# A change to a kernel

A Trainium2 kernel in Tile. Each change is traced through the code before it is run; then its result is given, and at the end why.

## The inputs

From the reference program:

~~~python
D_MODEL = 1024
BATCH = 1
SEQ = 512
DEPTH = 2
GRID_W = 64
CTX_LEN = 256
HEAD_DIM = 64
N_SLOTS = D_MODEL // HEAD_DIM
CONV_CH = D_MODEL // 2
CONV_W = 3
NA_HEADS = N_SLOTS // 2
NA_ROWS = 8
NA_COLS = 16
SWA_HEADS = N_SLOTS // 2
SWA_KV_HEADS = max(1, SWA_HEADS // 4)
SWA_WINDOW = 128
BLOCK = 128
DIFF_HEADS = N_SLOTS // 4
D_FF = 256 * math.ceil(8 * D_MODEL / 3 / 256)
N_EXPERTS = 8
TOP_K = 2
D_FF_EXPERT = D_FF // 2
ROPE_THETA = 10000.0
EPS = 1e-6
NEG = -1e30
N_EVEN = (DEPTH + 1) // 2
N_ODD = DEPTH // 2
NA_W = NA_HEADS * HEAD_DIM
EV_Q = 3 * CONV_CH + NA_W
EV_KV = 2 * NA_W
EV_OUT = CONV_CH + NA_W
C_Q = SWA_HEADS * HEAD_DIM
C_KV = SWA_KV_HEADS * HEAD_DIM
D_QK = DIFF_HEADS * 2 * HEAD_DIM
D_V = DIFF_HEADS * 2 * HEAD_DIM
OD_Q = C_Q + D_QK
OD_KV = 2 * C_KV + D_QK + D_V
OD_OUT = C_Q + D_V
kernel_name = 'hybrid_dit_conv_na_swa_diff_moe'
~~~

The reference program's inputs, by name, type and shape:

~~~text
x: float32 [1, 512, 1024]
c: float32 [1, 1024]
ctx: float32 [1, 256, 1024]
c_ctx: float32 [1024]
ada_w: float32 [2, 1024, 6144]
ada_b: float32 [2, 6144]
norm1_g: float32 [2, 1024]
norm2_g: float32 [2, 1024]
ev_w_in: float32 [1, 1024, 3072]
ev_conv_w: float32 [1, 3, 512]
ev_q_g: float32 [1, 64]
ev_k_g: float32 [1, 64]
ev_rpb: float32 [1, 8, 15, 31]
ev_w_out: float32 [1, 1024, 1024]
ffn_w1: float32 [1, 1024, 2816]
ffn_w3: float32 [1, 1024, 2816]
ffn_w2: float32 [1, 2816, 1024]
od_w_in: float32 [1, 1024, 2304]
od_cq_g: float32 [1, 64]
od_ck_g: float32 [1, 64]
od_sink: float32 [1, 8]
od_dq_g: float32 [1, 64]
od_dk_g: float32 [1, 64]
od_lam_q1: float32 [1, 64]
od_lam_k1: float32 [1, 64]
od_lam_q2: float32 [1, 64]
od_lam_k2: float32 [1, 64]
od_subln_g: float32 [1, 128]
od_w_out: float32 [1, 1024, 1024]
moe_router: float32 [1, 1024, 8]
moe_w1: float32 [1, 8, 1024, 1408]
moe_w3: float32 [1, 8, 1024, 1408]
moe_w2: float32 [1, 8, 1408, 1024]
~~~

## The kernel

This version passes the check below. Parts that the changes do not touch are left out, as marked.

~~~python
import math
from contextlib import ExitStack
from itertools import islice
import numpy as np
import concourse.bass as bass
import concourse.tile as tile
from concourse import mybir
from concourse.masks import make_identity
F32 = mybir.dt.float32
F16 = mybir.dt.float16
BF = mybir.dt.bfloat16
I32 = mybir.dt.int32
# ... lines 13 to 15 left out
PSUM = bass.MemoryType.PSUM
DRAM = bass.MemoryType.DRAM
D = 1024
KD = 8
NL = 512
NCX = 256
NT = NL + NCX
GW = 64
# ... lines 24 to 43 left out
ADV = 16
# ... lines 45 to 53 left out
PARTS = [(0, 4, 0), (4, 2, 1), (0, 2, 0), (2, 2, 0)]
# ... lines 55 to 60 left out
def _m1(w):
    k, n = w.shape
    return w.reshape(k // 128, 128, n // 128, 128).transpose(2, 1, 0, 3)
def _pairs(t):
    n, p, k, c = t.shape
    return np.ascontiguousarray(t.reshape(n // 2, 2, p, k, c).transpose(0, 2, 1, 3, 4)).reshape(n // 2, p, 2 * k * c)
def _m2(w, half=True):
# ... lines 68 to 72 left out
def _halves(w):
    k, n = w.shape
    t = w.reshape(k // 128, 128, 2, n // 2).transpose(2, 1, 0, 3)
    return np.ascontiguousarray(t).reshape(2, 128, -1)
# ... lines 77 to 91 left out
def rope_np():
    t = np.arange(NL)
    pos = np.stack([t // GW, t % GW], -1).astype(np.float32)
    inv = np.float32(10000.0) ** (-np.arange(16, dtype=np.float32) / np.float32(16))
    ang = pos[:, :, None] * inv
# ... lines 97 to 101 left out
def layouts(i):
    f = lambda n: np.asarray(i[n])
    perm = _perm()
    A = {}
# ... lines 106 to 108 left out
    A['w_ada'] = _pairs(_m1(aw[0])[ao[:2 * ADV]])
    rows = np.concatenate([aw[0].T.reshape(48, 128, D)[ao[2 * ADV:]], aw[1].T.reshape(48, 128, D)[ao]], 0)
    A['w_adr'] = np.ascontiguousarray(rows.reshape(-1, 2, 128, D).transpose(0, 2, 1, 3)).reshape(-1, 128, 2 * D)
    A['crow'] = np.ascontiguousarray(np.broadcast_to(np.concatenate([f('c')[0], f('c_ctx')])[None], (128, 2 * D)))
    ev = f('ev_w_in')[0]
    t = _m1(ev[:, :1536])
# ... lines 115 to 117 left out
    A['w_cv'] = _pairs(t[o])
    A['w_qkv'] = np.concatenate([_m2(ev[:, 1536 + 512 * j:2048 + 512 * j]) for j in range(3)], 0)
    A['w_evo'] = _halves(f('ev_w_out')[0])
    t1, t3 = _m1(f('ffn_w1')[0]), _m1(f('ffn_w3')[0])
    A['w_f13'] = _pairs(np.stack([t1, t3], 1).reshape(44, 128, 8, 128))
    A['w_f2'] = _halves(f('ffn_w2')[0])
    od = f('od_w_in')[0]
    A['w_cq'] = _m2(od[:, 0:512])
    A['w_ckv'] = _m2(od[:, 1024:1280], False)
# ... lines 127 to 133 stand in the diff
    A['w_m2'] = np.concatenate([_w2(mw2[e]) for e in range(NE)], 0)
    A['w_rt'] = np.ascontiguousarray(f('moe_router')[0].reshape(8, 128, 8).transpose(1, 0, 2)).reshape(128, 64)
    cols = [_col(f('ada_b')[0]), _col(f('ada_b')[1]), _col(f('norm1_g')[0]), _col(f('norm1_g')[1]),
            _col(f('norm2_g')[0]), _col(f('norm2_g')[1]), _col(f('c')[0]), _col(f('c_ctx')),
            f('ev_conv_w')[0].reshape(3, 4, 128).transpose(2, 1, 0).reshape(128, 12)]
    A['cols'] = np.ascontiguousarray(np.concatenate(cols, 1))
    rows = [f('ev_q_g')[0], f('ev_k_g')[0], f('od_cq_g')[0], f('od_ck_g')[0], f('od_dq_g')[0], f('od_dk_g')[0],
            f('od_lam_q1')[0], f('od_lam_k1')[0], f('od_lam_q2')[0], f('od_lam_k2')[0], f('od_subln_g')[0],
            f('od_sink')[0]]
    A['rows'] = np.ascontiguousarray(np.broadcast_to(np.concatenate(rows)[None], (128, 64 * 10 + 128 + 8)))
# ... lines 144 to 172 left out
class Stream:
    def __init__(self, nc, pool, blocks, ns, nb, ls):
        self.nc, self.pool, self.blocks = nc, pool, blocks
        self.ns, self.nb, self.ls = ns, nb, ls
        self.pos = self.nload = self.nsplit = 0
# ... lines 178 to 196 left out
    def slot(self, i, kind, cols):
# ... lines 198 to 200 left out
        if where not in ('base', 'pool'):
            assert last < (self.nsplit if kind == 'st' else self.pos), (kind, i, last)
# ... lines 203 to 215 left out
    def split_to(self, j):
        nc = self.nc
        while self.nsplit < min(j, len(self.blocks)):
            i = self.nsplit
            self.load_to(i + 1)
            key, ap, cols = self.blocks[i]
            st = self.st.pop(i)
            if key[0] == 'adr':
                self.hl[i] = self.raw(key, st)
                self.nsplit += 1
                self.load_to(i + 1 + self.depth())
                continue
            if key in self.kept:
                hi, lo = (self.kept[key].tile([128, cols], F16, name=f"wk{i}_{z}") for z in range(2))
            else:
                hi, lo = self.slot(i, 'hl', cols)
            w = cols // (4 if key in self.fine else 1)
            for c in range(0, cols, w):
                x, h, l = (z[:, c:c + w] for z in (st, hi, lo))
                nc.scalar.activation(h, x, AF.Copy, scale=self.scale)
                nc.vector.scalar_tensor_tensor(out=l, in0=x, scalar=SW, in1=h, op0=OP.mult, op1=OP.subtract)
            self.hl[i] = (hi, lo)
            self.nsplit += 1
            self.load_to(i + 1 + self.depth())
    def get(self, key):
        while self.blocks[self.pos][0][0] == 'adr':
            self.split_to(self.pos + 1)
            self.hl.pop(self.pos)
            self.pos += 1
        i = self.pos
        assert self.blocks[i][0] == key, (self.blocks[i][0], key)
        j, n = i + 1, self.ls
        while n > 0 and j < len(self.blocks):
            n -= self.blocks[j][0][0] != 'adr'
            j += 1
        self.split_to(j)
        self.pos += 1
        return self.hl.pop(i)
# ... lines 254 to 261 left out
class K:
    def __init__(self, tc, A, dbg=None, stop=None):
        self.tc, self.nc, self.A, self.dbg, self.stop = tc, tc.nc, A, dbg or {}, stop
# ... lines 265 to 267 left out
    def rs_of(self, pool, ss, n, dim, tag):
# ... lines 269 to 276 left out
        for _ in range(3):
            if n <= 2:
                for i in range(n):
                    c = slice(i, i + 1)
# ... lines 281 to 286 left out
    def mm1(self, ps, wh, wl, k, ah, al, segs, first, last, kk=None):
        mm = self.nc.tensor.matmul
        kk = k if kk is None else kk
        for p, (w, a) in enumerate(((wh, ah), (wh, al), (wl, ah))):
            for s0, sn in segs:
                mm(ps[:, s0:s0 + sn], w[:, k, :], a[:, kk, s0:s0 + sn], start=first and p == 0, stop=last and p == 2)
    def mm2(self, ps, wh, wl, k, ah, al, kk, t0, first, last):
        mm = self.nc.tensor.matmul
        mm(ps, ah[:, kk, t0:t0 + 128], wh[:, k, :], start=first, stop=False)
        mm(ps, ah[:, kk, t0:t0 + 128], wl[:, k, :], start=False, stop=False)
        mm(ps, al[:, kk, t0:t0 + 128], wh[:, k, :], start=False, stop=last)
    def ada_block(self, l, b, pspool, tag, bufs=2):
        nc = self.nc
        wh, wl = self.S.get(('ada', l, b))
        wh = wh.rearrange("p (j k c) -> p j k c", j=2, k=8)
        wl = wl.rearrange("p (j k c) -> p j k c", j=2, k=8)
        ps = pspool.tile([128, 2, 4], F32, name=f"adaps{l}_{b}", tag=tag, bufs=bufs)
        for j in range(2):
            for k in range(8):
                nc.tensor.matmul(ps[:, j, :], wh[:, j, k, :], self.sT[:, k, :], start=k == 0, stop=False)
                nc.tensor.matmul(ps[:, j, 0:2], wl[:, j, k, :], self.sT[:, k, 0:2], start=False, stop=k == 7)
        red = self.small.tile([128, 2, 2], F32, name="adared", tag="adared", bufs=2)
        nc.vector.tensor_reduce(out=red, in_=ps.rearrange("p j (h t) -> p j t h", h=2), axis=AX.X, op=OP.add)
        self.ada_use(l, b, red, 2, DESC)
    def ada_raw(self, key, st):
        nc = self.nc
        _, l, b = key
        nt = 1 if l and b >= 8 else 2
        red = self.small.tile([128, 2, 2], F32, name="adred", tag="adred", bufs=4)
        for j in range(2):
            for t in range(nt):
# ... lines 318 to 320 left out
        self.ada_use(l, b, red, nt, 1.0)
    def ada_use(self, l, b, red, nt, sc):
# ... lines 323 to 326 left out
        for j, cc in enumerate((c0, c1)):
            nc.vector.scalar_tensor_tensor(out=mod[:, cc, 0:nt], in0=red[:, j, 0:nt], scalar=sc,
                                           in1=self.adab[l][:, cc:cc + 1].broadcast_to([128, nt]), op0=OP.mult, op1=OP.add)
        which, k = c0 // 8, c0 % 8
        if which in (1, 4):
            i = 2 * l + (which == 4)
            g = self.g16[i]
            nc.vector.tensor_scalar(self.nA[i][:, k, 0:nt], mod[:, c0, 0:nt], 1.0, g[:, k:k + 1], op0=OP.add, op1=OP.mult)
            nc.vector.tensor_scalar(self.nB[i][:, k, 0:nt], mod[:, c1, 0:nt], SA, None, op0=OP.mult)
        elif which in (2, 5):
            i = 2 * l + (which == 5)
            nc.vector.tensor_scalar(self.gate[i][:, k:k + 2, 0:nt], mod[:, c0:c1 + 1, 0:nt], DESC, None, op0=OP.mult)
# ... lines 339 to 341 left out
    def norm_steps(self, i, part, src, ss, a, npool, pspool, pstag, natural=False, inplace=False, n_out=None, bufs=2,
                   afb=3, aftag="af", afw=512, n16=None):
        nc = self.nc
        t0, nt, mc = PARTS[part]
        w = nt * 128
        if len(ss.shape) == 3:
            ss = self.ssq_sum(npool, ss, part)
        rs = self.rs_of(self.small, ss, nt, D, f"nrm{nt}")
        n = src if inplace else npool.tile([128, nt, D], F32, name=f"n{i}_{part}", tag=f"n{min(part, 2)}")
        cw = D // 2 if n16 is not None else D
        for c in range(0, D, cw):
            for t in range(nt):
# ... lines 354 to 359 left out
        if n_out is not None:
            for t in range(nt):
# ... lines 362 to 364 left out
        for k in range(KD):
            yield
            ps = pspool.tile([128, 512], F32, name=f"nps{i}_{k}", tag=pstag, bufs=bufs)
            for t in range(nt):
                nc.tensor.transpose(ps[:, t * 128:(t + 1) * 128], n[:, t0 + t if inplace else t, k * 128:(k + 1) * 128],
                                    self.ident)
# ... lines 371 to 382 left out
        if n16 is not None:
            yield
            for c in range(0, D, 512):
                for t in range(nt):
# ... lines 387 to 393 left out
    def resid(self, dt, part, ps, gi, pool, pspool, tag, bufs=2, ssq=None):
        nc = self.nc
        t0, nt, mc = PARTS[part]
        w = nt * 128
        g = self.gate[gi]
        y = pool.tile([128, 512 if part < 2 else 256], F32, name=f"yT{gi}_{dt}_{part}", tag="yT", bufs=3)
        nc.scalar.activation(y[:, 0:w], ps[:, 0:w], AF.Copy, scale=g[:, dt, mc:mc + 1])
        tp = pspool.tile([128, 512], F32, name=f"ytp{gi}_{dt}_{part}", tag=tag, bufs=bufs)
        for t in range(nt):
            nc.tensor.transpose(tp[:, t * 128:(t + 1) * 128], y[:, t * 128:(t + 1) * 128], self.ident)
        hs = self.h[:, t0:t0 + nt, dt * 128:(dt + 1) * 128]
        nc.vector.tensor_tensor(out=hs, in0=hs, in1=tp[:, 0:w].rearrange("p (t c) -> p t c", t=nt), op=OP.add)
        if ssq is not None and dt in SSQ:
            c, c0 = SSQ[dt]
            for t in range(t0, t0 + nt):
                self.sumsq(pool, self.h, ssq[:, t, c:c + 1], t, c0 * 128, (dt + 1) * 128)
    def gate_send(self, gi, pool, pspool, tag, bufs=2):
# ... lines 411 to 421 stand in the diff
        v = self.gd[gi].rearrange("a c -> (a c)")
        src = bass.AP(tensor=v.tensor, offset=v.offset + 512 * half, ap=[[0, 128], [D, 2], [1, 512]])
        self.nc.sync.dma_start(out=g, in_=src)
        return g
    def resid_rows(self, t, half, ps, g, pool, ssq, tag="yT", bufs=2):
        V = self.nc.vector
        c = slice(512 * half, 512 * half + 512)
        y = pool.tile([128, 512], F32, name=f"yg{t}_{half}", tag=tag, bufs=bufs)
        V.tensor_tensor(out=y, in0=ps, in1=g[:, t // 4, :], op=OP.mult)
        V.tensor_tensor(out=self.h[:, t, c], in0=self.h[:, t, c], in1=y, op=OP.add)
        self.sumsq(pool, self.h, ssq[:, t, half:half + 1], t, 512 * half, 512 * half + 512)
    def ssq_sum(self, pool, ssq, part):
        t0, nt, mc = PARTS[part]
        ss = self.small.tile([128, nt], F32, name="sst", tag=f"sst{nt}", bufs=2)
        self.nc.vector.tensor_reduce(out=ss, in_=ssq[:, t0:t0 + nt, :], axis=AX.X, op=OP.add)
        return ss
    def blocks(self):
        A, o = self.A, []
        def add(key, name, i):
            ap = A[name][i]
            o.append((key, ap, ap.shape[-1]))
        def dyn(key, name, s, j):
            w = A[name].rearrange("(e j) p c -> e j p c", e=NE)
            o.append((key, lambda: w[bass.ds(self.eid[s], 1), j].rearrange("x p c -> (x p) c"), w.shape[-1]))
# ... lines 446 to 460 left out
        def rows(key, name, half, k0, n):
            o.append((key, A[name][half][:, 512 * k0:512 * (k0 + n)], 512 * n))
        for j in range(4):
            rows(('evo', j), 'w_evo', j // 2, 4 * (j % 2), 4)
# ... lines 465 to 471 left out
        for j in range(12):
            rows(('f2', j), 'w_f2', j // 6, sum(F2K[:j % 6]), F2K[j % 6])
            if j % 2 == 0:
                ada(*rest[n])
                n += 1
        assert n == len(rest)
        for nm in ('cq', 'ckv', 'dq', 'dk', 'dv'):
# ... lines 479 to 485 stand in the diff
                f(('m13', s, j), 'w_m13', s, j)
            for j in range(8):
                f(('m2', s, j), 'w_m2', s, j)
        return o
    def setup(self, ctx):
        nc, tc, A = self.nc, self.tc, self.A
        self.cpool = ctx.enter_context(tc.tile_pool(name="cpool", bufs=1))
        self.small = ctx.enter_context(tc.tile_pool(name="small", bufs=1))
        self.wpool = ctx.enter_context(tc.tile_pool(name="wpool", bufs=1))
        self.big = ctx.enter_context(tc.tile_pool(name="big", bufs=1))
        self.dram = ctx.enter_context(tc.tile_pool(name="dram", bufs=1, space=DRAM))
        self.S = Stream(nc, self.wpool, self.blocks(), 2, 4, 2)
        self.S.fine = FINE
        self.S.raw = self.ada_raw
# ... lines 500 to 508 left out
        self.ident = cp.tile([128, 128], F32, name="ident")
        make_identity(nc, self.ident)
# ... lines 511 to 513 left out
        self.gd = {}
# ... lines 515 to 522 left out
        self.gate = [cp.tile([128, 8, 2], F32, name=f"gate{i}") for i in range(4)]
# ... lines 524 to 530 left out
    def late_consts(self):
        nc, A, cp = self.nc, self.A, self.cpool
        self.rows = cp.tile([128, 776], F32, name="rows")
        nc.sync.dma_start(out=self.rows, in_=A['rows'])
# ... lines 535 to 537 left out
        nc.vector.tensor_scalar(self.gq, self.rows[:, 0:64], 0.125, None, op0=OP.mult)
        self.gk = self.rows[:, 64:128]
    def qk_raw(self, ps, nh, rawp, name, bufs=6, sqb=2):
# ... lines 541 to 543 left out
        nc.scalar.activation(raw, ps, AF.Copy, scale=DESC)
# ... lines 545 to 547 left out
    def q_stack(self, pool, y, parity):
# ... lines 549 to 554 left out
        else:
            base = qs.rearrange("p (x d) -> p x d", d=64)
            def ap(off, gs):
                t = base[:, off:off + 1, :]
                pat = [list(z) for z in t.ap]
                return bass.AP(tensor=t.tensor, offset=t.offset, ap=[pat[0], [gs * 64, 2], [128, 4], pat[-1]])
# ... lines 561 to 573 left out
    def transp16(self, pspool, tag, srcs, dst, eng, bufs=2):
        nc = self.nc
        n = len(srcs)
        tp = pspool.tile([128, n, 128], F16, name="tp16", tag=tag, bufs=bufs)
        for j, s in enumerate(srcs):
            nc.tensor.transpose(tp[:, j, :], s, self.id16)
        nc.any.tensor_copy(dst, tp)
# ... lines 581 to 586 left out
    def layer0_qkv(self, a, Qs, Ks, Kl, V9):
        nc, tc = self.nc, self.tc
        ah, al = a[:, 0], a[:, 1]
        with ExitStack() as c:
            pp = c.enter_context(tc.tile_pool(name="pqkv", bufs=1, space=PSUM))
            def weights(j):
                return [z.rearrange("p (k c) -> p k c", k=4) for z in self.S.get(('qkv', j))]
            psq = []
            with tc.tile_pool(name="np0", bufs=1) as npool:
                self.S.extend(npool, *SX0, 9)
                self.S.ls = LS0
                ss = self.small.tile([128, 6], F32, name="ss0")
# ... lines 599 to 608 left out
                steps = [self.norm_steps(0, part, self.x0, ss[:, t0:t0 + nt], a, npool, pp, "tp", inplace=True, bufs=3, afb=2)
                         for part, (t0, nt, _) in enumerate(PARTS[0:2])]
# ... lines 611 to 613 left out
                def gemm(k, t):
                    if k == 0:
                        tag, n = ("g", 5) if t < 5 else ("tp", 3)
                        psq.append(pp.tile([128, 512], F32, name=f"psq{t}", tag=tag, bufs=n))
                    self.mm2(psq[t], wq[k // 4][0], wq[k // 4][1], k % 4, ah, al, k, t * 128, k == 0, k == 7)
                for k in range(KD + 1):
                    if k < KD:
                        self.ada_block(0, k, pp, "tp", 3)
# ... lines 622 to 628 left out
                for k in range(KD):
# ... lines 630 to 633 left out
            rp = c.enter_context(tc.tile_pool(name="rp", bufs=1))
            pend = []
            def proc(kind, t, raw, rs):
# ... lines 637 to 643 left out
                sl = slice(t * 128, (t + 1) * 128)
                if kind == 'q':
                    qs = self.q_stack(rp, y, 'alt')
                    pend.append(lambda: self.transp16(pp, "tp", [qs[:, j * 128:(j + 1) * 128] for j in range(8)],
                                                      Qs[:, :, sl], 'v', 3))
                else:
                    ks, kl = self.k_stack(rp, y, 8)
                    kf, lf = ks.rearrange("p h s d -> p (h s d)"), kl.rearrange("p h d -> p (h d)")
                    def go():
                        self.transp16(pp, "tp", [kf[:, j * 128:(j + 1) * 128] for j in range(8)], Ks[:, :, sl], 'v', 3)
                        self.transp16(pp, "tp", [lf[:, j * 128:(j + 1) * 128] for j in range(4)], Kl[:, :, sl], 's', 3)
# ... lines 655 to 659 left out
            for gi, kind in enumerate("qkv"):
                if gi:
                    w = [weights(2 * gi + j) for j in range(2)]
                cur = []
                for t in range(6):
                    if gi:
                        ps = pp.tile([128, 512], F32, name=f"ps{kind}{t}", tag="g", bufs=5)
                        for k in range(KD):
                            self.mm2(ps, w[k // 4][0], w[k // 4][1], k % 4, ah, al, k, t * 128, k == 0, k == 7)
# ... lines 669 to 695 left out
    def paired(self, a, b):
# ... lines 697 to 700 left out
        for k, x in order:
            left[k, x[3]] = left.get((k, x[3]), 0) + 1
# ... lines 703 to 721 left out
    def na_attention(self, Qs, Ks, Kl, V9, yT, ap, pp):
        nc = self.nc
        A = self.A
# ... lines 725 to 737 left out
        def products(u):
# ... lines 739 to 743 left out
            u['S'] = ps = pp.tile([128, 512], F32, name=f"S{q}_{h}", tag="S", bufs=3)
            qs = slice(q * 128, q * 128 + 128)
            def keys(t):
# ... lines 747 to 751 left out
                return bass.AP(tensor=v.tensor, offset=v.offset, ap=pat)
# ... lines 753 to 782 left out
        def transp(u):
            flush()
            P = u.pop('P')
            tp = pp.tile([128, 512], F32, name="PT", tag="PT", bufs=2)
            for c in range(4):
                nc.tensor.transpose(tp[:, c * 128:(c + 1) * 128], P[:, c * 128:(c + 1) * 128], self.ident)
            hi = ap.tile([128, 4, 128], F16, name="Phi", tag="Phi", bufs=3)
            lo = ap.tile([128, 4, 128], F16, name="Plo", tag="Plo", bufs=3)
            tv = tp.rearrange("p (c q) -> p c q", c=4)
            nc.scalar.activation(hi, tv, AF.Copy)
            nc.vector.tensor_tensor(out=lo, in0=tv, in1=hi, op=OP.subtract)
            u['PT'] = hi, lo
# ... lines 795 to 801 left out
        def pv(u):
            q = u['q']
            hi, lo = u.pop('PT')
# ... lines 805 to 817 left out
            if h % 4 == 3:
# ... lines 819 to 830 left out
                def fin():
                    tp = pp.tile([128, 2, 2, 128], F16, name="oT", tag="PT", bufs=2)
                    for s in range(2):
                        for b in range(2):
                            nc.tensor.transpose(tp[:, s, b, :], o16[:, s, b * 128:(b + 1) * 128], self.id16)
                    nc.vector.tensor_copy(yT[:, :, 4 + 2 * g:6 + 2 * g, q * 128:(q + 1) * 128], tp)
                pend.append([0, fin])
            return 0.35
        yield from self.attention(units, [scores, transp, pv], NLAG)
        flush(0)
    def conv_gemm(self, a, yT, cp, pp):
# ... lines 842 to 844 left out
        def block():
            j = nblk[0]
            wh, wl = self.S.get(('cv', j))
            for b in range(8 + 2 * j, min(10 + 2 * j, ADV)):
                post.append(lambda b=b: self.ada_block(0, b, pp, "PT"))
            nblk[0] += 1
            return wh.rearrange("p (j k c) -> p j k c", j=2, k=8), wl.rearrange("p (j k c) -> p j k c", j=2, k=8)
        post = []
        def gemm(w, j):
            ps = pp.tile([128, 1024], F32, name="cvps", tag="G", bufs=1)
            for k in range(KD):
                self.mm1(ps, w[0][:, j], w[1][:, j], k, ah, al, CHUNKS, k == 0, k == 7)
                yield 0.98
# ... lines 858 to 860 left out
        for c in range(0, 4, 2):
            ys = []
            for ci in range(2):
                w = block()
                ps = yield from gemm(w, 0)
                gc = cp.tile([128, NT], F32, name="gc", tag="gc", bufs=1)
                nc.scalar.activation(gc, ps[:, 0:NT], AF.Copy, scale=DESC)
                ps = yield from gemm(w, 1)
                z = cp.tile([128, NT], F32, name="z", tag="z", bufs=1)
                nc.vector.scalar_tensor_tensor(out=z, in0=ps[:, 0:NT], scalar=DESC, in1=gc, op0=OP.mult, op1=OP.mult)
# ... lines 871 to 885 left out
                while post:
                    post.pop(0)()
                    yield 0.8
            w = block()
            if c:
                self.gate_send(0, cp, pp, "PT")
            for ci in range(2):
                ps = yield from gemm(w, ci)
# ... lines 894 to 896 left out
                nc.scalar.activation(yT[:, 0, c + ci, :], yc, AF.Copy)
                nc.vector.tensor_tensor(out=yT[:, 1, c + ci, :], in0=yc, in1=yT[:, 0, c + ci, :], op=OP.subtract)
            while post:
                post.pop(0)()
                yield 0.8
    def layer0(self):
# ... lines 903 to 905 left out
        a = self.big.tile([128, 2, KD, NT], F16, name="aT0", tag="B")
        with ExitStack() as c:
# ... lines 908 to 916 left out
            yT = self.a1 = self.big.tile([128, 2, KD, NT], F16, name="yT0", tag="A")
# ... lines 918 to 923 left out
            interleave([(self.conv_gemm(a, yT, ap, pp), 97.0), (self.na_attention(Qs, Ks, Kl, V9, yT, ap, pp), 50.0)])
        self.dump('yT0', yT)
# ... lines 926 to 930 left out
        with ExitStack() as c:
            rp = c.enter_context(tc.tile_pool(name="ro0", bufs=1))
            pp = c.enter_context(tc.tile_pool(name="po0", bufs=1, space=PSUM))
            self.ssq = self.small.tile([128, 6, 3], F32, name="ssq1", tag="ssq", bufs=2)[:, :, 0:2]
            norm = None
            for half in range(2):
                grow = self.gate_rows(0, half, rp)
                ws = [[z.rearrange("p (k c) -> p k c", k=4) for z in self.S.get(('evo', 2 * half + j))] for j in range(2)]
                for t in range(6):
                    if half and t == 4:
                        norm = self.norm_steps(1, 0, self.h, self.ssq, yT, rp, pp, "n")
                        next(norm)
                    ps = pp.tile([128, 512], F32, name=f"eops{half}_{t}", tag="m", bufs=4)
                    for k in range(KD):
                        self.mm2(ps, *ws[k // 4], k % 4, yT[:, 0], yT[:, 1], k, t * 128, k == 0, k == 7)
                        if norm is not None and k % 2:
                            next(norm, None)
                    self.resid_rows(t, half, ps, grow, rp, self.ssq)
# ... lines 949 to 951 left out
    def ffn(self):
        nc, tc = self.nc, self.tc
        a = self.a1
        with ExitStack() as c:
            fp = c.enter_context(tc.tile_pool(name="fp", bufs=1))
            pp = c.enter_context(tc.tile_pool(name="pf", bufs=1, space=PSUM))
            gT = fp.tile([128, 2, 22, NT], F16, name="gT")
            norm = self.norm_steps(1, 1, self.h, self.ssq, a, fp, pp, "ad", aftag="gf")
# ... lines 960 to 967 stand in the diff
                        ps = pp.tile([128, 512], F32, name=f"f{f}_{i}_{part}", tag="m", bufs=6)
                        for k in range(KD):
                            self.mm1(ps, w[0][:, i], w[1][:, i], k, a[:, 0, :, s0:s0 + sn], a[:, 1, :, s0:s0 + sn],
                                     [(0, sn)], k == 0, k == 7)
                            if k % 2:
                                next(norm, None)
                        p.append(ps)
                    s = fp.tile([128, 512], F32, name="s", tag="s", bufs=3)
                    nc.scalar.activation(s[:, 0:sn], p[0][:, 0:sn], AF.Silu, scale=DESC)
                    g = fp.tile([128, 512], F32, name="g", tag="gf", bufs=3)
# ... lines 978 to 982 left out
            self.ssq = self.small.tile([128, 6, 3], F32, name="ssq2", tag="ssq", bufs=2)[:, :, 0:2]
            self.hd = self.dram.tile([4, 128, D], F32, name="h_spill")
            norm = None
            for half in range(2):
                grow = self.gate_rows(1, half, fp)
                ps = [pp.tile([128, 512], F32, name=f"f2_{half}_{t}", tag="m", bufs=6) for t in range(6)]
                def gemm(t, ws):
                    for w, k0, n in ws:
                        for k in range(n):
                            kk = k0 + k
                            self.mm2(ps[t], *w, k, gT[:, 0], gT[:, 1], kk, t * 128, kk == 0, kk == 21)
                            if norm is not None and kk % 2:
                                next(norm, None)
                    if ws[-1][1] + ws[-1][2] == 22:
                        self.resid_rows(t, half, ps[t], grow, fp, self.ssq, "s", 3)
# ... lines 998 to 1000 left out
                for j, n in enumerate(F2K):
                    w = [z.rearrange("p (k c) -> p k c", k=n) for z in self.S.get(('f2', 6 * half + j))]
# ... lines 1003 to 1006 left out
                    for t in range(6):
                        if half and j == 5 and t == 4:
                            a = self.a2 = self.big.tile([128, 2, KD, NT], F16, name="aT2", tag="A")
                            norm = self.norm_steps(2, 0, self.h, self.ssq, a, fp, pp, "ad", natural=True, inplace=True, aftag="gf")
# ... lines 1011 to 1016 left out
    def spill(self, d0, d1):
        d = slice(d0 * 128, d1 * 128)
        for t in range(4):
            self.nc.sync.dma_start(out=self.hd[t, :, d], in_=self.h[:, t, d])
    def odd_consts(self, pool, tmp):
        nc = self.nc
        rows = self.rows
# ... lines 1024 to 1028 left out
        for kind, c, sc in (('cq', 128, 0.125), ('ck', 192, 1.0), ('dq', 256, 0.125), ('dk', 320, 1.0)):
            self.gain[kind] = rows[:, c:c + 64]
            if sc != 1.0:
                self.gain[kind] = pool.tile([128, 64], F32, name="gain" + kind)
                nc.vector.tensor_scalar(self.gain[kind], rows[:, c:c + 64], sc, None, op0=OP.mult)
# ... lines 1034 to 1036 left out
        nc.vector.tensor_copy(self.idb, self.ident)
        self.gsub = pool.tile([128, 128], F32, name="gsub")
        nc.vector.tensor_scalar(self.gsub, rows[:, 640:768], (1.0 - LAM_INIT) * SA, None, op0=OP.mult)
        self.nsink = pool.tile([128, 8], F32, name="nsink")
        nc.vector.tensor_scalar(self.nsink, rows[:, 768:776], -1.0, None, op0=OP.mult)
        pr = pool.tile([128, 2, 64], F32, name="lampr")
        lv = rows[:, 384:640].rearrange("p (m q d) -> p m q d", m=2, q=2)
# ... lines 1044 to 1050 left out
    def od_gemms(self, a, kinds, T, rp, pp, gb, tpb):
# ... lines 1052 to 1054 left out
        def proc(kind, t, raw, rs, nh):
# ... lines 1056 to 1077 left out
            sl = slice(t * 128, (t + 1) * 128)
            if kind in ('cq', 'dq'):
                qs = self.q_stack(rp, y, 'alt' if kind == 'dq' else 'half')
                pend.append(lambda: self.transp16(pp, "PT", [qs[:, j * 128:(j + 1) * 128] for j in range(8)],
                                                  T[kind][:, :, sl], 'v', tpb))
            else:
                ks, kl = self.k_stack(rp, y, nh)
                kf, lf = ks.rearrange("p h s d -> p (h s d)"), kl.rearrange("p h d -> p (h d)")
                def go():
                    self.transp16(pp, "PT", [kf[:, j * 128:(j + 1) * 128] for j in range(nh)],
                                  T[kind][:, 0:nh, sl], 'v', tpb)
                    self.transp16(pp, "PT", [lf[:, j * 128:(j + 1) * 128] for j in range(nh // 2)],
                                  T[kind][:, nh:nh + nh // 2, sl], 's', tpb)
# ... lines 1091 to 1099 left out
        def tables(kind):
# ... lines 1101 to 1105 left out
            for x in range(2):
                for b in range(2):
                    o = slice(32 * x + 16 * b, 32 * x + 16 * b + 16)
                    i = slice(32 * x + 16 - 16 * b, 32 * x + 32 - 16 * b)
# ... lines 1110 to 1113 left out
        for kind in kinds:
# ... lines 1115 to 1118 left out
            w = [self.S.get((nm, j)) for j in range(nb)]
            w = [(h.rearrange("p (k c) -> p k c", c=N), l.rearrange("p (k c) -> p k c", c=N)) for h, l in w]
            kb = 8 // nb
            nt = 4 if kind in ('cq', 'dq') else 6
            for t in range(nt):
                ps = pp.tile([128, N], F32, name=f"ps{kind}{t}", tag="S" if t % 2 and kind in ('cq', 'ck') else "G", bufs=gb)
                for k in range(KD):
                    self.mm2(ps, w[k // kb][0], w[k // kb][1], k % kb, ah, al, k, t * 128, k == 0, k == 7)
                    yield 0.65 * N / 512
                f = flush(1)
                if f:
                    yield f
# ... lines 1131 to 1148 left out
            while prev and kind == kinds[-1]:
                f = flush(1)
                if f:
                    yield f
                proc(*prev.pop(0))
        f = flush(0)
        if f:
            yield f
    def swa(self, T, yT, ap, pp, tpb):
# ... lines 1158 to 1170 left out
        def products(u):
# ... lines 1172 to 1177 left out
            u['S'] = ps = pp.tile([128, 1024], F32, name=f"cS{n}_{h}", tag="S", bufs=2)
            qs = slice(n * 128, n * 128 + 128)
# ... lines 1180 to 1206 left out
        def transp(u):
            flush()
            u['PT'] = self.p_transp(u.pop('P'), (span(u['q'])[1] + 256) // 128, ap, pp, tpb)
            return 0.5
        def pv(u):
            n, h = u['q'], u['h']
            hi, lo = u.pop('PT')
# ... lines 1214 to 1222 left out
            if h % 4 == 3:
                g = h // 4
                hs = slice(4 * g, 4 * g + 4)
# ... lines 1226 to 1229 left out
                self.o_heads(ex, O[n], yT, 2 * g, n, ap, pp, pend, tpb)
            return 0.45
        yield from self.attention(units, [scores, transp, pv], SLAG)
        flush(0)
    def p_transp(self, P, nch, ap, pp, tpb):
# ... lines 1235 to 1238 left out
        while c0 < nch:
            n = min(4, nch) if nch <= 4 else min(3, nch - c0)
            tp = pp.tile([128, 4, 128], F32, name="PT", tag="PT", bufs=tpb)
            for c in range(n):
                nc.tensor.transpose(tp[:, c, :], P[:, (c0 + c) * 128:(c0 + c + 1) * 128], self.ident)
            nc.scalar.activation(hi[:, c0:c0 + n], tp[:, 0:n], AF.Copy)
            nc.vector.tensor_tensor(out=lo[:, c0:c0 + n], in0=tp[:, 0:n], in1=hi[:, c0:c0 + n], op=OP.subtract)
            c0 += n
        return hi, lo
    def o_heads(self, den, O, yT, d0, q, ap, pp, pend, tpb):
# ... lines 1249 to 1256 left out
        self.o_out(on, 256, yT, d0, q, ap, pp, pend, tpb)
    def o_out(self, on, w, yT, d0, q, ap, pp, pend, tpb):
# ... lines 1259 to 1263 left out
        def fin():
            tp = pp.tile([128, 2, nb, 128], F16, name="oT", tag="PT", bufs=tpb)
            for s in range(2):
                for b in range(nb):
                    nc.tensor.transpose(tp[:, s, b, :], o16[:, s, b * 128:(b + 1) * 128], self.id16)
            nc.vector.tensor_copy(yT[:, :, d0:d0 + nb, q * 128:(q + 1) * 128], tp)
        pend.append([0, fin])
    def diff(self, T, yT, ap, p2, pp, tpb):
# ... lines 1272 to 1283 left out
        def products(u):
# ... lines 1285 to 1287 left out
            u['S'] = ps = pp.tile([128, 1024], F32, name=f"dS{n}_{m}", tag="S", bufs=2)
            qs = slice(n * 128, n * 128 + 128)
# ... lines 1290 to 1321 left out
        def transp(u):
# ... lines 1323 to 1325 left out
            u['PT'] = self.p_transp(u.pop('P'), 6, ap, pp, tpb)
            return 0.65
        def pv(u):
# ... lines 1329 to 1332 left out
            hi, lo = u.pop('PT')
# ... lines 1334 to 1344 left out
            if hd == 3:
# ... lines 1346 to 1360 left out
                nc.vector.tensor_tensor(out=on.rearrange("p (h d) -> p h d", h=4), in0=os_,
                                        in1=self.gsub.unsqueeze(1).broadcast_to([128, 4, 128]), op=OP.mult)
                self.o_out(on, 512, yT, 4, n, ap, pp, pend, tpb)
                pend[-1].append(n)
            return 1.0
        yield from self.attention(units, [scores, transp, pv], DLAG)
        flush(0)
# ... lines 1368 to 1385 stand in the diff
        with ExitStack() as c:
            yp = c.enter_context(tc.tile_pool(name="yp", bufs=1))
            yT = yp.tile([128, 2, KD, NL], F16, name="yT1")
            lp = c.enter_context(tc.tile_pool(name="lp", bufs=1))
            T = dict(done=set())
            T['cq'] = self.kp.tile([128, 8, NL], F16, name="Qc")
            T['ck'] = lp.tile([128, 3, NT], F16, name="Kc")
            T['dk'] = self.kp.tile([128, 12, NT], F16, name="Kd")
            with tc.tile_pool(name="oc", bufs=1) as tmp:
# ... lines 1395 to 1397 left out
                self.nat = self.small.tile([128, 4], I32, name="nat")
                nc.vector.tensor_copy(self.nat, nf)
            with ExitStack() as c2:
                ap = c2.enter_context(tc.tile_pool(name="ap1", bufs=1))
                pp = c2.enter_context(tc.tile_pool(name="pa1", bufs=1, space=PSUM))
                with tc.tile_pool(name="rp1", bufs=1) as rp:
                    g = self.od_gemms(a, ['cq', 'ck', 'dq', 'dk'], T, rp, pp, 2, 2)
                    norm = self.norm_steps(2, 1, self.h, self.ssq, a, ap, pp, "S", natural=True, inplace=True, afb=PB, aftag="P", afw=768)
# ... lines 1406 to 1414 left out
                    swa = self.swa(T, yT, ap, pp, 2)
                    interleave([(g, GEMM_W), (swa, SWA_W)])
                ro = c2.enter_context(tc.tile_pool(name="ro1", bufs=1))
                c3 = c2.enter_context(ExitStack())
                p2 = c3.enter_context(tc.tile_pool(name="ap2", bufs=1))
                self.ndiff = 0
                g = self.diff(T, yT, ap, p2, pp, 2)
                interleave([(self.od_gemms(a, ['dv'], T, None, pp, 2, 2), 31.0), (islice(g, NDIF), 20.0)])
                ht = self.ht = self.big.tile([128, 6 * D], F32, name="h_1", tag="A")
                self.h = ht[:, 0:4 * D].rearrange("p (t c) -> p t c", t=4)
# ... lines 1425 to 1431 stand in the diff
                c3.close()
                qk = [T['cq'].rearrange("p a t -> p (a t)")]
                kd = T['dk'].rearrange("p a t -> p (a t)")
                qk += [kd[:, 4 * D * z:4 * D * z + 4 * D] for z in range(2)]
                self.wfix = [fixed_slot('st', f"qk{i}", z) for i, z in enumerate(qk)]
                self.S.extend(fixed=self.wfix)
                self.S.load_to(self.S.nsplit + self.S.depth())
                self.dump('yT1', yT)
                at = self.big.tile([128, 12 * D], F16, name="aT3", tag="B")
                self.at3 = at
                self.aT3 = at[:, 0:8 * D].rearrange("p (z k t) -> p z k t", z=2, k=KD)
                self.n16 = [z.rearrange("p (t c) -> p t c", t=4)
                            for z in (at[:, 8 * D:12 * D], ht[:, 4 * D:6 * D].bitcast(F16))]
                self.n_d = self.dram.tile([NL, D], F32, name="n_d")
                rn = c2.enter_context(tc.tile_pool(name="ro2", bufs=1))
                self.lg = self.small.tile([128, 4, 8], F32, name="lg")
# ... lines 1448 to 1453 left out
                norm = [self.norm_steps(3, 2 + half, self.h, self.ssq, self.aT3, rn, pp, "G", n_out=self.n_d, n16=self.n16)
                        for half in range(2)]
                next(norm[0])
                for _ in self.od_out(1, yT, ro, pp, "S"):
# ... lines 1458 to 1461 left out
                def logits(k, ts):
                    for t in ts:
                        self.mm2(lg[:, t, :], wrh, wrl, k, self.aT3[:, 0], self.aT3[:, 1], k, t * 128, k + t == 0,
                                 k == 7 and t == 3)
                for k in range(KD):
                    logits(k, (0, 1))
                for k in range(-1, KD):
# ... lines 1469 to 1475 left out
    def route(self, rp, pp, hook):
# ... lines 1477 to 1529 left out
        pos = t3("pos")
        V.tensor_copy(pos, pq[:, 0:4, :])
        pm = t3("pm")
        V.scalar_tensor_tensor(out=pm, in0=pos, scalar=1.0, in1=M, op0=OP.add, op1=OP.mult)
# ... lines 1534 to 1555 left out
        self.S.scale = self.ms.tile([128, 1], F32, name="sw")
# ... lines 1557 to 1621 left out
                to = rp.tile([128, 8, 2], F32, name="to")
# ... lines 1623 to 1633 left out
        def excess():
# ... lines 1635 to 1640 left out
            for i in range(2):
                for dst, src in ((self.pk, pos), (self.ek, eo), (self.ck, cb.unsqueeze(1).broadcast_to(b3))):
# ... lines 1643 to 1662 left out
    def prep(self, C, slots, xg, mp, pp, nb=2, cm=CM, ohs=None):
# ... lines 1664 to 1668 left out
        for k in range(KD):
            tp = pp.tile([128, 512], F32, name="xtp", tag="t", bufs=2)
# ... lines 1671 to 1687 left out
    def expert(self, C, slots, w13, w2, xT, mp, pp, done, wt=None, mid=None, nb=2, cm=CM, midj=6, beside=None, rows=None):
        nc = self.nc
        CB = 256 if C <= 256 else 512
        gate = self.gate[3]
# ... lines 1692 to 1708 left out
        for j in range(11):
            wh, wl = (z.rearrange("p (j k c) -> p j k c", j=2, k=8) for z in w13(j))
# ... lines 1711 to 1724 left out
        py = []
# ... lines 1726 to 1730 left out
        def back():
            d, y = ys.pop(0)
            tp = pp.tile([128, max(2, len(slots)), 128], F32, name="ytp", tag="t", bufs=2)
# ... lines 1734 to 1768 left out
    def overflow(self):
        nc, tc, A = self.nc, self.tc, self.A
        CO = NL - min(CAPS)
        NS = 4
        P3 = CO // NS
        sl = [(i * P3, P3) for i in range(NS)]
# ... lines 1775 to 1879 left out
        to, c0, c1 = self.A['out'], 0, D
# ... lines 1881 to 1897 left out
def build(tc, A, dbg=None, stop=None):
# ... lines 1899 to 1920 left out
    feed, A = {}, {}
    for n, a in arrays.items():
        feed[f"in_{n}_dram"] = a
        A[n] = nc.dram_tensor(f"in_{n}_dram", a.shape, mybir.dt.from_np(a.dtype), kind="ExternalInput").ap()
# ... lines 1925 to 1930 left out
~~~

## The check

Each version is built for the chip and then run in the instruction-level simulator with its race detector on. The run must end, and the outputs must be finite and agree with the reference within bounds. A version can fail by a data race, a semaphore race, a deadlock, NaN or inf, wrong values, a read of memory that it has not written, or a refusal by the build. The simulator fills memory that was never written with NaN and refuses most reads of bytes that still belong to an earlier tile. Tile gives a tile its slot at its first write; tiles of one tag take their slots in the order in which the code first writes them, while other ready work may be reordered; a deadlock over slots is found when the kernel is built. The race detector takes semaphore waits and drains, with what follows from them, as order. Queue order serves between TensorE's matmuls and transposes, except in the row-tile case below; on another engine it does not order a compute instruction's write after an earlier compute instruction's read, whatever the distance. It also counts as data races, when nothing orders them, two engines on one PSUM bank and 32-partition quadrant, reads included; two matmuls from different row tiles of one tiling mode into one bank and quadrant; and two Pool instructions in which different Q7 cores both read or both write the same 16 partitions, the cores being counted from each operand's start partition. A wait on an engine's compute instruction covers its earlier compute instructions. Most reads of SBUF or PSUM bytes last written under another tensor's name are refused, padding included.

## Change 1, to the kernel above

~~~diff
--- before.py
+++ after.py
@@ -127,7 +127,7 @@
     A['w_dq'] = _m2(od[:, 512:1024])
     A['w_dk'] = _m2(od[:, 1280:1792])
     A['w_dv'] = _m2(od[:, 1792:2304])
-    A['w_odo'] = _pairs(_m1(f('od_w_out')[0]))
+    A['w_odo'] = _halves(f('od_w_out')[0])
     mw1, mw3, mw2 = f('moe_w1')[0], f('moe_w3')[0], f('moe_w2')[0]
     A['w_m13'] = np.concatenate([_pairs(np.stack([_m1(mw1[e]), _m1(mw3[e])], 1).reshape(22, 128, 8, 128))
                                  for e in range(NE)], 0)
@@ -411,11 +411,15 @@
         nc = self.nc
         tp = pspool.tile([128, 512], F32, name=f"gtp{gi}", tag=tag, bufs=bufs)
         gc = pool.tile([128, 16], F32, name="gc16", tag="gc16", bufs=1)
-        nc.vector.tensor_copy(gc.rearrange("p (t k) -> p t k", t=2), self.gate[gi].rearrange("p k t -> p t k"))
-        nc.tensor.transpose(tp[0:16, 0:128], gc, self.ident)
+        nt = 1 if gi > 1 else 2
+        n = 8 * nt
+        gc = gc[:, 0:n]
+        nc.vector.tensor_copy(gc.rearrange("p (t k) -> p t k", t=nt), self.gate[gi][:, :, 0:nt].rearrange("p k t -> p t k"))
+        nc.tensor.transpose(tp[0:n, 0:128], gc, self.ident)
         r = pool.tile([16, 128], F32, name="grow16", tag="grow16", bufs=1)
-        nc.vector.tensor_copy(r, tp[0:16, 0:128])
-        self.gd[gi] = self.dram.tile([16, 128], F32, name=f"gate_d{gi}")
+        r = r[0:n, :]
+        nc.vector.tensor_copy(r, tp[0:n, 0:128])
+        self.gd[gi] = self.dram.tile([n, 128], F32, name=f"gate_d{gi}")
         nc.sync.dma_start(out=self.gd[gi], in_=r)
     def gate_rows(self, gi, half, pool):
         g = pool.tile([128, 2, 512], F32, name=f"grow{gi}_{half}", tag="grow", bufs=1)
@@ -479,7 +483,7 @@
             for j in range(A['w_' + nm].shape[0]):
                 add((nm, j), 'w_' + nm, j)
         for j in range(4):
-            add(('odo', j), 'w_odo', j)
+            rows(('odo', j), 'w_odo', j // 2, 4 * (j % 2), 4)
         for s in range(NE):
             f = dyn if s else lambda key, name, s, j: add(key, name, j)
             for j in range(11):
@@ -960,8 +964,8 @@
             next(norm)
             for f in range(22):
                 w = [z.rearrange("p (j k c) -> p j k c", j=2, k=8) for z in self.S.get(('f13', f))]
-                if f == 6:
-                    self.gate_send(1, fp, pp, "ad")
+                if f in (6, 18):
+                    self.gate_send(1 + f // 18, fp, pp, "ad")
                 for part, (s0, sn) in enumerate(CHUNKS):
                     p = []
                     for i in range(2):
@@ -1368,18 +1372,24 @@
     def od_out(self, half, yT, rp, pp, tag):
         if half == 0:
             ls, self.S.ls = self.S.ls, 0
-            self.odw = [[z.rearrange("p (j k c) -> p j k c", j=2, k=8) for z in self.S.get(('odo', j))] for j in range(4)]
+            self.odw = [[z.rearrange("p (k c) -> p k c", k=4) for z in self.S.get(('odo', j))] for j in range(4)]
             self.S.ls = ls
-        sl = slice(256 * half, 256 * half + 256)
-        for d in range(8):
-            wh, wl = (z[:, d % 2] for z in self.odw[d // 2])
-            ps = pp.tile([128, 256], F32, name="odps", tag=tag, bufs=2)
-            for k in range(KD):
-                self.mm1(ps, wh, wl, k, yT[:, 0, :, sl], yT[:, 1, :, sl], [(0, 256)], k == 0, k == 7)
-            self.resid(d, 2 + half, ps, 2, rp, pp, "PT", ssq=self.ssq)
-            if half and d % 2 and d < 7:
-                self.S.split_to(self.S.pos + d // 2 + 1)
-            yield 2.9
+            g = self.odg = rp.tile([128, 1, D], F32, name="grow2")
+            v = self.gd[2].rearrange("a c -> (a c)")
+            self.nc.sync.dma_start(out=g[:, 0, :], in_=bass.AP(tensor=v.tensor, offset=v.offset, ap=[[0, 128], [1, D]]))
+        n = 0
+        for t in (2 * half, 2 * half + 1):
+            for c in range(2):
+                ps = pp.tile([128, 512], F32, name="odps", tag=tag, bufs=2)
+                for k in range(KD):
+                    self.mm2(ps, *self.odw[2 * c + k // 4], k % 4, yT[:, 0], yT[:, 1], k, t * 128, k == 0, k == 7)
+                    if k == 3:
+                        yield 2.9
+                self.resid_rows(t, c, ps, self.odg[:, :, 512 * c:512 * c + 512], rp, self.ssq, "yT", 1)
+                n += 1
+                if half and n < 4:
+                    self.S.split_to(self.S.pos + n)
+                yield 2.9
     def layer1(self):
         nc, tc = self.nc, self.tc
         hd, a = self.hd, self.a2
@@ -1425,7 +1435,7 @@
                 for t in range(4):
                     nc.gpsimd.indirect_dma_start(out=self.h[:, t, :], out_offset=None, in_=hd.rearrange("t p c -> (t p) c"),
                                                  in_offset=bass.IndirectOffsetOnAxis(ap=self.nat[:, t:t + 1], axis=0))
-                self.ssq = self.small.tile([128, 6, 3], F32, name="ssq3", tag="ssq", bufs=2)
+                self.ssq = self.small.tile([128, 6, 3], F32, name="ssq3", tag="ssq", bufs=2)[:, :, 0:2]
                 while self.ndiff < 2:
                     next(g)
                 interleave([(g, DIFF_W), (self.od_out(0, yT, ro, pp, "G"), OUT_W)])
~~~

### Trace

1. The hunks, in order.
- `w_odo` changes from `_pairs(_m1(...))` to `_halves(...)`: DRAM shape [2, 128, 4096].
- `gate_send`: for `gi > 1` only column 0 of the gate is sent; `gc`, `tp`, `r` are sliced to 8 and `gd[gi]` is [8, 128].
- `blocks`: the four `odo` blocks come through `rows`, 2048 columns each.
- `ffn`: a second `gate_send`, for gate 2, at `f == 18`; tags "ad" (PSUM), "gc16", "grow16".
- `od_out`: `mm2` into [128, 512] PSUM tiles, new tile `grow2` [128, 1, 1024] fp32 in `rp`, `resid_rows` with tag "yT", bufs 1.
- `ssq3` is sliced to two columns.

2. Weight layout. `_halves` with k = n = 1024 gives [half, p, k, 512]. `rows(('odo', j), 'w_odo', j // 2, 4 * (j % 2), 4)` takes half 0, k 0..3 for j = 0; half 0, k 4..7 for j = 1; half 1 for j = 2, 3. In `od_out`, `self.odw[2 * c + k // 4]` with `k % 4`: c = 0, k = 5 picks block 1, chunk 1, which is row chunk 5 of half 0; c = 1, k = 7 picks block 3, chunk 3, row chunk 7 of half 1. The old blocks held 2·8·128 = 2048 columns, so stream slot sizes and the count of four held blocks are unchanged. The indices agree.

3. Matmul shapes. `mm2` uses `ah[:, kk, t0:t0 + 128]` as stationary and `wh[:, k, :]` of 512 columns as moving. `yT` is [128, 2, 8, 512], and t runs 0, 1 for half 0 and 2, 3 for half 1, so the largest slice is 384:512. The output of 512 fp32 fills one bank, which is the limit given by the Trainium skill, PSUM — Partial Sum Buffer. `start` is set at k = 0 only, on the first of three matmuls. The tile grows from 1 KiB to 2 KiB per partition, still one bank, and tags "G" and "S" already hold tiles of 512 and 1024 fp32. PSUM use does not rise.

4. Does the `yield` at `k == 3` break the open group? For half 0 the generator is interleaved with `diff`, whose printed tiles use tags "S" and "PT". The group sits in its own "G" tile, so another tile's `start` lands in another bank. One "odps" tile is open at a time and "G" has two slots. For half 1 the tag is "S" and the norm steps run beside it on "G". The total yielded per half is 2 tiles × 2 halves × 2 = 8 yields of 2.9, the same as the old 8. The caller's loop therefore makes the same number of trips.

5. `gate_send` index. f = 6 gives `1 + 0 = 1`, with nt = 2, n = 16 and the old behaviour. f = 18 gives `1 + 1 = 2`, with nt = 1, n = 8. The copy writes `gc[:, 0:8]` and reads `gate[2][:, :, 0:1]`. In `ada_raw`, `nt = 1 if l and b >= 8 else 2`, so gate 2 has only column 0 written, and only that column is read. The transpose of [128, 8] writes `tp[0:8, 0:128]`; VectorE reads exactly that, writes `r[0:8]`, and the DMA reads `r[0:8]`. No unwritten part of these three tiles is read.

6. Is `gate[2]` written by f = 18? This is a moved read: before, it was first read in layer 1. `ada_use` writes `self.gate[2 * l + (which == 5)]`, so gate 2 needs the four layer-1 blocks with `which == 2`. Layer 0 has 24 ada blocks, of which `ADV = 16` go through `ada_block`, leaving 8 raw ones; layer 1 adds 24, for 32 raw blocks. The f2 loop places 6 of `rest` (j even), so 26 lie earlier in the stream. The send of gate 1 at f = 6 in the passing code shows the 8 layer-0 raw blocks, which hold gate 1 if the order puts `which` 5 last, are done by then. The test `b >= 8` puts layer-1 blocks 0..7 on shift and scale and, in natural order, blocks 8..11 on gate 2. That makes them raw blocks 16..19 of 32. With one raw block per f13 block and 26 placed by f = 21, raw block 19 stands near f = 15; `get` also splits `ls` blocks ahead. The order `ao` and the placement of `rest` among the f13 blocks are left out, so this count supports f = 18 without proving it.

7. Gate rows. `gd[2]` flat index is k·128 + p, the model column. The DMA reads `[[0, 128], [1, D]]`, 1024 elements of an 8 × 128 tile, in bounds; the zero step is on the source, which the Trainium skill, DMA: Bandwidth & Descriptors, allows. The AP names `v.tensor`, so Tile orders this read after the store to `gd[2]`. `resid_rows` reads `g[:, t // 4, :]`, and t ≤ 3 gives index 0 of the size-1 dim. The gate already carries `DESC`, as `resid` used it with no further scale. `grow2` is written in half 0 and both halves receive the same pool `ro`, which stays open after `c3.close()`.

8. `resid_rows` operands. The first `tensor_tensor` has one PSUM input and one SBUF input, all from partition 0. With bufs 1, each `y` is written, then read by the add, and the next `y` waits on that release; neither depends on a later instruction, so no cycle forms. The old `resid` calls with tag "yT" bufs 3 in `ro` are gone, leaving one bufs value there. The removed transposes and ScalarE copies take their "PT" tiles with them; remaining dependencies are tracked per tile. `self.h[:, t]` is token-major, filled by the indirect DMAs traced before `od_out(0)` starts, in the same token order the old transposed add used.

9. Sums of squares. `sumsq` writes `ssq[:, t, c]` for c = 0, 1, t = 0..3. `ssq_sum` reads `ssq[:, 0:2, :]` for part 2 after half 0 and `ssq[:, 2:4, :]` for part 3. The slice `[:, :, 0:2]` removes the third column, now unwritten. Where `norm[1]` is first advanced is left out; the last write, t = 3, c = 1, precedes the final yield, as the old last `resid` did.

10. Weight slot reuse. Old calls: `pos + 1`, `+2`, `+3` after d = 1, 3, 5, each after blocks 0, 1, 2 were finished. New calls: n = 1 after (t = 2, c = 0), n = 2 after (2, 1), n = 3 after (3, 0). All four `odo` blocks are still needed at n = 1 and n = 2: blocks 0, 1 by (3, 0), blocks 2, 3 by (3, 1). Does the first split take a slot of a live block? The constructor gives `nb = 4`, which four held blocks would fill. A pool-tag slot would make the split's ScalarE and VectorE writes wait for matmuls of t = 3; those need only `yT`, held weights and an "S" slot. The slot for (3, 0) was used by (2, 0), released by its VectorE multiply, traced before the split. The slot for (3, 1) was released by the multiply of (2, 1), which the scheduler may place ahead of a blocked split. A fixed slot is guarded by `assert last < ... self.pos`, which passes once blocks are fetched, so reuse there would overwrite live weights. The body of `slot` is left out, and the printed lines do not show which kind is taken.

11. SBUF in `ro`. Old: "yT" 3 × 1024 B = 3072 B. New: "yT" 2048 B plus `grow2` 4096 B = 6144 B, a rise of 3 KiB per partition while `ap2` is open. The total cannot be formed from the printed lines.

12. Weighing. No printed line shows a fault. Open risks are the 3 KiB of SBUF, the early splits of step 10 and the timing of gate 2. The riskiest new access is the read of `gate[2]` at f = 18: `[:, :, 0:nt]` closes the unwritten column, and the count in step 6 places its writes earlier. The forecast is a pass.

Verdict before the run: it passes the check (chance of passing: 57 in 100).

### Result

The version passed the check.

## Why change 1 passed

A near version read memory that it had not written, or went out of bounds:

~~~text
RuntimeError: Attempt to read data for sbuf tensor gate2_109 (id: 25) accessed memory that's partially uninitialized
~~~

From that version to this one:

~~~diff
--- before.py
+++ after.py
@@ -412,9 +412,13 @@
         tp = pspool.tile([128, 512], F32, name=f"gtp{gi}", tag=tag, bufs=bufs)
         gc = pool.tile([128, 16], F32, name="gc16", tag="gc16", bufs=1)
-        nc.vector.tensor_copy(gc.rearrange("p (t k) -> p t k", t=2), self.gate[gi].rearrange("p k t -> p t k"))
-        nc.tensor.transpose(tp[0:16, 0:128], gc, self.ident)
+        nt = 1 if gi > 1 else 2
+        n = 8 * nt
+        gc = gc[:, 0:n]
+        nc.vector.tensor_copy(gc.rearrange("p (t k) -> p t k", t=nt), self.gate[gi][:, :, 0:nt].rearrange("p k t -> p t k"))
+        nc.tensor.transpose(tp[0:n, 0:128], gc, self.ident)
         r = pool.tile([16, 128], F32, name="grow16", tag="grow16", bufs=1)
-        nc.vector.tensor_copy(r, tp[0:16, 0:128])
-        self.gd[gi] = self.dram.tile([16, 128], F32, name=f"gate_d{gi}")
+        r = r[0:n, :]
+        nc.vector.tensor_copy(r, tp[0:n, 0:128])
+        self.gd[gi] = self.dram.tile([n, 128], F32, name=f"gate_d{gi}")
         nc.sync.dma_start(out=self.gd[gi], in_=r)
     def gate_rows(self, gi, half, pool):
~~~

The change adds a `gate_send` for gate 2 at `f == 18`. The old body copied the whole [128, 8, 2] gate tile. That was sound for gates 0 and 1, the only ones sent in the earlier kernel, because `ada_block` passes 2 to `ada_use`, layer 0's raw blocks get `nt = 2`, and the passing check shows both columns written.

Gate 2 belongs to layer 1. There `ada_raw` sets `nt = 1 if l and b >= 8 else 2`, and `ada_use` writes only `self.gate[i][:, k:k + 2, 0:nt]`. Column 1 of gate 2 is then never written: 8 of 16 values per partition.

The near version kept `self.gate[gi].rearrange("p k t -> p t k")` with `t=2`, and the message names that tensor: `gate2_109` "partially uninitialized". The message does not name the instruction; the VectorE copy into `gc` is the likely reader.

The lines that keep this version right are `nt = 1 if gi > 1 else 2` and `self.gate[gi][:, :, 0:nt]`, with `gc`, `tp`, `r` and `gd` cut to `n = 8`. `od_out` reads 1024 elements, exactly the 8 × 128 stored.

The rule, read only bytes already written, comes from the message; which column is written comes from the code. In the near version the extra column would likely reach only unused rows of `gd[2]` (not run on a chip).

The trace in hindsight. Step 5 decided it: it tied `nt = 1 if l and b >= 8 else 2` to the slice `[:, :, 0:nt]`.

Step 6 rested on left-out lines (`ao`, the placement of `rest`) and a guessed one raw block per f13 block; step 5's link of gate 2 to `b >= 8` rests on the same order, which the near version's message supports. Steps 9 and 10 rested on left-out lines (`norm[1]`, `slot`), and step 11 formed no total.

In the simulator the pass settles that column 0 of gate 2 is written by `f == 18` and that the early splits of step 10 spoil no held `odo` block; the pass also settles that the extra 3072 B fit.

To carry over. When a change calls an existing helper with a new index, check the writer's extent for that index (here `0:nt`) against the helper's read of the whole tile, and carry the narrower extent through every staging tile.
